# A change to a kernel

A Trainium2 kernel in raw Bass. Each change is traced through the code before it is run; then its result is given, and at the end why.

## The inputs

From the reference program:

~~~python
D_MODEL = 2048
BATCH = 1
SEQ = 256
DEPTH = 2
N_MIXERS = 2
SSD_EXPAND = 2
D_INNER = SSD_EXPAND * D_MODEL
HEAD_DIM = 64
N_HEADS = D_INNER // HEAD_DIM
N_GROUPS = 8
HEADS_PER_GROUP = N_HEADS // N_GROUPS
D_STATE = 128
CONV_WIDTH = 5
CHUNK = 128
D_BC = N_GROUPS * D_STATE
D_XBC = D_INNER + 2 * D_BC
D_IN_PROJ = D_INNER + D_XBC + 2 * N_HEADS
DT_MIN = 1e-3
DT_MAX = 1e-1
A_INIT_MIN = 1.0
A_INIT_MAX = 16.0
POOL_WINDOWS = (2, 4, 8, 16)
N_POOL_GROUPS = len(POOL_WINDOWS)
POOL_GROUP_DIM = D_MODEL // N_POOL_GROUPS
D_FF = 4 * D_MODEL
DEEPNORM_ALPHA = (2.0 * DEPTH) ** 0.25
DEEPNORM_BETA = (8.0 * DEPTH) ** -0.25
LN_EPS = 1e-5
RMS_EPS = 1e-5
N_SSD_LAYERS = (DEPTH + 1) // 2
N_POOL_LAYERS = DEPTH // 2
kernel_name = "bidir_ssd_pool_hybrid_deepnorm"
_drawn_inputs = setup_inputs
def setup_inputs(seed: int = 0) -> dict:
    key = jax.random.key(seed)
    ks = jax.random.split(key, 20)
    f32 = jnp.float32
    nrm = lambda k, shape: jax.random.normal(k, shape, f32)
    x = nrm(ks[0], (BATCH, SEQ, D_MODEL))
    ssd_in_proj = nrm(ks[1], (N_SSD_LAYERS, D_MODEL, D_IN_PROJ)) * D_MODEL ** -0.5
    ssd_conv_w = nrm(ks[2], (N_SSD_LAYERS, CONV_WIDTH, 1, D_XBC)) * CONV_WIDTH ** -0.5
    ssd_conv_b = 0.01 * nrm(ks[3], (N_SSD_LAYERS, D_XBC))
    u_dt = jax.random.uniform(ks[4], (N_SSD_LAYERS, 2, N_HEADS), f32)
    dt0 = jnp.exp(u_dt * (math.log(DT_MAX) - math.log(DT_MIN)) + math.log(DT_MIN))
    dt0 = jnp.maximum(dt0, 1e-4)
    ssd_dt_bias = dt0 + jnp.log(-jnp.expm1(-dt0))
    ssd_A_log = jnp.log(jax.random.uniform(ks[5], (N_SSD_LAYERS, 2, N_HEADS), f32, A_INIT_MIN, A_INIT_MAX))
    ssd_D = 1.0 + 0.1 * nrm(ks[6], (N_SSD_LAYERS, N_HEADS))
    ssd_norm_w = 1.0 + 0.1 * nrm(ks[7], (N_SSD_LAYERS, D_INNER))
    ssd_out_proj = nrm(ks[8], (N_SSD_LAYERS, D_INNER, D_MODEL)) * (D_INNER ** -0.5 * DEEPNORM_BETA)
    pool_w = nrm(ks[9], (N_POOL_LAYERS, N_POOL_GROUPS, POOL_GROUP_DIM, POOL_GROUP_DIM)) * (POOL_GROUP_DIM ** -0.5 * DEEPNORM_BETA)
    pool_b = 0.01 * nrm(ks[10], (N_POOL_LAYERS, N_POOL_GROUPS, POOL_GROUP_DIM))
    pool_scale = 1.0 + 0.1 * nrm(ks[11], (N_POOL_LAYERS, D_MODEL))
    mlp_w1 = nrm(ks[12], (DEPTH, D_MODEL, D_FF)) * D_MODEL ** -0.5
    mlp_w2 = nrm(ks[13], (DEPTH, D_FF, D_MODEL)) * (D_FF ** -0.5 * DEEPNORM_BETA)
    ln_mix_g = 1.0 + 0.1 * nrm(ks[14], (DEPTH, D_MODEL))
    ln_mix_b = 0.01 * nrm(ks[15], (DEPTH, D_MODEL))
    ln_ffn_g = 1.0 + 0.1 * nrm(ks[16], (DEPTH, D_MODEL))
    ln_ffn_b = 0.01 * nrm(ks[17], (DEPTH, D_MODEL))
    return {"x": x, "ssd_in_proj": ssd_in_proj, "ssd_conv_w": ssd_conv_w, "ssd_conv_b": ssd_conv_b,
            "ssd_dt_bias": ssd_dt_bias, "ssd_A_log": ssd_A_log, "ssd_D": ssd_D, "ssd_norm_w": ssd_norm_w,
            "ssd_out_proj": ssd_out_proj, "pool_w": pool_w, "pool_b": pool_b, "pool_scale": pool_scale,
            "mlp_w1": mlp_w1, "mlp_w2": mlp_w2, "ln_mix_g": ln_mix_g, "ln_mix_b": ln_mix_b,
            "ln_ffn_g": ln_ffn_g, "ln_ffn_b": ln_ffn_b}
def setup_inputs(seed=0):
    import zlib
    import numpy as np
    out = dict(_drawn_inputs(seed))
    spreads = {}
    factors = {'ssd_conv_b': 8.0, 'ssd_D': 2.688, 'pool_b': 8.0, 'ln_mix_b': 3.93, 'ln_ffn_b': 4.138}
    for name, (base, spread) in spreads.items():
        noise = np.random.default_rng([zlib.crc32(name.encode()), seed]).standard_normal(out[name].shape)
        drawn = base * np.exp(spread * noise) if base else spread * noise
        out[name] = __import__('jax').numpy.asarray(drawn.astype(out[name].dtype))
    for name, factor in factors.items():
        out[name] = (out[name] * factor).astype(out[name].dtype)
    return out
~~~

## The kernel

This version passes the check below. Parts that the changes do not touch are left out, as marked.

~~~python
from contextlib import ExitStack
import concourse.bass as bass
from concourse import mybir
F32 = mybir.dt.float32
F32R = mybir.dt.float32r
ALU = mybir.AluOpType
ACT = mybir.ActivationFunctionType
P = 128
DM = 2048
T = 256
TT = T // P
DEPTH = 2
# ... lines 13 to 25 left out
CK = 8
CHUNKS = DFF // (CK * P)
# ... lines 28 to 35 left out
class Pos:
    def __init__(self, base, step=0, loop=None):
        self.base, self.step, self.loop = base, step, loop
    def __add__(self, k):
        return Pos(self.base + k, self.step, self.loop)
    def times(self, k):
        return Pos(self.base * k, self.step * k, self.loop)
    def half(self):
        assert self.step % 2 == 0
        return Pos(self.base // 2, self.step // 2, self.loop)
    def slot(self, n):
        assert self.step % n == 0
        return self.base % n
    @property
    def n(self):
        return self.base if self.loop is None else self.loop * self.step + self.base
# ... lines 52 to 55 left out
def wait(eng, sem, pos):
    if pos.loop is None and pos.base <= 0:
# ... lines 58 to 64 left out
Q_SSD, S_SSD = Q_P1 + 2, S_P1 + 16
Q_D3, S_D3 = Q_SSD + 3 * 8, S_SSD + 3 * 48
Q_M0, S_M0 = Q_D3 + 8, S_D3 + 16
Q_POOL, S_POOL = Q_M0 + 4 + 2 * (CHUNKS - 1), S_M0 + 32 * CHUNKS
Q_M1, S_M1 = Q_POOL + 4, S_POOL + 8
# ... lines 70 to 73 left out
def build(nc, a, out):
    with ExitStack() as ctx:
# ... lines 76 to 85 left out
        hT = [sb("hTh", [P, CK, T], F32R), sb("hTl", [P, CK, T], F32R)]
# ... lines 87 to 185 left out
        def alt_bank(i, n):
            return Bank(alt[i], alt_free[i], alt_full[i], n, n + 1, n + 1)
# ... lines 188 to 198 left out
        def add_f(eng, g, u):
            t, hh = u // 2, u % 2
            for d in range(2):
                src = f_rows[d, bass.ds(g.times(HPG).n + 4 * hh, 4), t * P:(t + 1) * P]
                eng.dma_start(unit[u][:, d], src.partition_broadcast(P), accum_op=ALU.add).then_inc(f_in[u], 16)
# ... lines 204 to 206 left out
        def _(sp):
# ... lines 208 to 214 left out
            def load_down(s, w, row, n, subs=CK // SUBK):
                for i in range(subs):
                    load(s + i, w[:, bass.ds(row + SUBK * i, SUBK), n * NB:(n + 1) * NB])
            def load_mlp(s0, layer):
                with sp.Fori(0, CHUNKS) as c:
                    s = Pos(s0, 32, c)
                    for j in range(2):
                        for i in range(KT // SUBK):
                            load(s + (8 * j + i), w1[layer][:, SUBK * i:SUBK * (i + 1), bass.ds(c * (CK * P) + j * NB, NB)])
                    for n in range(4):
                        load_down(s + (16 + 4 * n), w2[layer], c * CK, n)
# ... lines 226 to 240 left out
            with sp.Fori(0, 3) as c:
# ... lines 242 to 244 left out
                for n in range(4):
                    load_down(s + (16 + 4 * n), out_w, c * CK, n)
                load_in(s + 32, c * (2 * NB) + (XS0 + 3 * NB))
                load_in(s + 40, c * (2 * NB) + 3 * NB)
            for half in range(2):
                for n in range(4):
                    load_down(Pos(S_D3 + 8 * half + 2 * n), out_w, 3 * CK + 4 * half, n, 2)
            load_mlp(S_M0, 0)
            for g in range(4):
                for i in range(2):
                    load(Pos(S_POOL + 2 * g + i), pool_w[g][:, SUBK * i:SUBK * (i + 1), :])
# ... lines 256 to 266 left out
        def _(pe):
            def rows(t):
                return slice(t * P, (t + 1) * P)
            def products(lhs, kts, t, q, s, first, last):
                bk = bank(q)
                if first:
                    wait(pe, bk.free[t], bk.need)
                dst = bk.tiles[t][:]
                for i, kt in enumerate(kts):
# ... lines 276 to 279 left out
                    end = last and i == len(kts) - 1
                    pe.matmul(dst, lhs[1][:, kt, rows(t)], hi, start=first and i == 0, stop=False)
# ... lines 282 to 300 left out
            def down(q, s, after=none, kts=range(CK), n=0):
                for t in range(TT):
                    products(hT, kts, t, q, s, True, True)
                    after(2 * n + t)
            def turn_x(first, t, ready, quarters=range(4)):
                for i in quarters:
                    u = first + 4 * t + i
                    ready(t, i)
                    wait(pe, tr_lo, Pos(u - 1))
                    for k in range(CT):
                        mm = pe.transpose(tb[u % 2][:, k * P:(k + 1) * P],
                                          x[:, t, (CT * i + k) * P:(CT * i + k + 1) * P], ident[:])
                    mm.then_inc(tr_done, 1)
            def by_tiles(lhs, groups, amid=None):
                for t in range(TT):
                    for j, (q, s, kts) in enumerate(groups):
                        if t == 1 and j == len(groups) - 1 and amid is not None:
                            n = len(kts) // 2 if len(kts) > 4 else 0
                            if n:
                                products(lhs, kts[:n], t, q, s, True, False)
                            amid()
                            products(lhs, kts[n:], t, q, s + n // SUBK, n == 0, True)
                        else:
                            products(lhs, kts, t, q, s, True, True)
            def wide_renewed(q, s, first, ready):
                turn_x(first, 0, ready, (2, 3))
                products(xT, range(0, 8), 0, q, s, True, False)
                pe.wait_ge(tr_lo, first + 3)
                products(xT, range(8, 12), 0, q, s + 4, False, False)
                turn_x(first, 1, ready, (0, 1))
                products(xT, range(12, 16), 0, q, s + 6, False, True)
                turn_x(first, 1, ready, (2, 3))
                products(xT, range(0, 8), 1, q, s, True, False)
                pe.wait_ge(tr_lo, first + 8)
# ... lines 335 to 449 left out
            with pe.Fori(0, 3) as c:
# ... lines 451 to 455 left out
                pe.wait_ge(gy_lo, ge.times(4).n)
                for n in range(4):
                    down(q + (2 + n), s + (16 + 4 * n), lambda k: chain(ge, 4 + k), n=n)
                wide(q + 6, s + 32)
                wide_z(q + 7, s + 40, go, ge)
            def x_ready(i):
                def ready(t, j):
                    if t == 0 and j == 3:
                        pe.wait_ge(t0_gain_q3, i + 1)
                    else:
                        pe.wait_ge(ln_vec[t], LN_BASE[t][i] + 8 + j)
                return ready
            g7 = Pos(7)
            pe.wait_ge(gy_lo, 4 * 7)
            def last_ssd(k):
                if LAST_SSD.get(k, 7) < 7:
                    chain(g7, LAST_SSD[k])
                if k == 5:
                    turn_gy(g7)
# ... lines 475 to 482 stand in the diff
                    wait(pe, lo_ready, s + (i + 1))
                    for m in range(CT):
                        for j in range(SUBK):
                            pe.matmul(up_banks[u.slot(2)][m][:], whi[:, slot, j, m * P:(m + 1) * P],
                                      xT_both[:, SUBK * i + j].rearrange("p m n -> p (m n)"),
                                      start=i == 0 and j == 0, stop=False)
                    for m in range(CT):
                        for j in range(SUBK):
                            kt = SUBK * i + j
                            end = kt == KT - 1
                            mm = pe.matmul(up_banks[u.slot(2)][m][:, 0:T], wlo[:, slot, j, m * P:(m + 1) * P],
                                           xT[0][:, kt, :], start=False, stop=end)
                        if m == CT - 1:
                            mm.then_inc(w_used, 1)
                        elif end:
                            mm.then_inc(up_full, 1)
            def first_chunk(q, s, u, n, first_group):
                wide_renewed(q, s, *first_group)
                wide(q + 1, s + 8, lambda k: turn_h(u, k) if k < TT else None)
                for t in range(TT):
                    pe.wait_ge(h_lo[t], (u + 1).n)
                    products(hT, range(0, 4), t, q + 2, s + 16, True, False)
                    turn_h(u + 1, t)
                for t in range(TT):
                    pe.wait_ge(h_lo[t], (u + 2).n)
                    products(hT, range(4, 8), t, q + 2, s + 18, False, True)
                down(q + 3, s + 20)
                for i in range(2):
                    down(alt_bank(i, n), s + (24 + 4 * i))
            def mlp_chunk(q, s, u, n, last=False):
                for p in (q, q + 1):
                    for t in range(TT):
                        pe.wait_ge(acc_free[p.slot(2)][t], p.half().n)
                up(u, s)
                for i in range(2):
                    for t in range(TT):
                        pe.wait_ge(alt_free[i][t], n.n)
                up(u + 1, s + 8)
                pe.wait_ge(up_lo, (u.times(2) + 2).n)
                for t in range(TT):
                    products(hT, range(0, 4), t, q, s + 16, True, False)
                pe.wait_ge(up_lo, (u.times(2) + 4).n)
# ... lines 525 to 535 stand in the diff
                with pe.Fori(0, CHUNKS - 2) as c:
                    mlp_chunk(Pos(q0 + 4, 2, c), Pos(s0 + 32, 32, c), Pos(v0, 2, c), Pos(n0 + 1, 1, c))
                mlp_chunk(Pos(q0 + 2 + 2 * last), Pos(s0 + 32 * last), Pos(v0 + 2 * (last - 1)), Pos(n0 + last), last=True)
            mlp(Q_M0, S_M0, 0, 0, 0)
            def pool_x(g):
                if g < 3:
                    pe.wait_ge(ln_vec[0], LN_BASE[0][1] + 8 + g)
                else:
                    pe.wait_ge(t0_gain_q3, 2)
                pe.wait_ge(ln_act[1], 4 + g + 1)
                halo = WINDOWS[-1] // 2
                for u in (2 * g, 2 * g + 1):
                    pe.wait_ge(tr_lo, 8 + u - 3)
                    for k in range(2):
                        ch = 2 * u + k
                        lhs = [x[:, t, ch * P:(ch + 1) * P] for t in range(TT)]
                        col = k * T
                        pe.matmul(mix[u % 4][:, col:col + P + halo], lhs[0], bands[:, g, 0, 0:P + halo],
                                  start=True, stop=False)
# ... lines 555 to 565 left out
            pool_groups = [(Pos(Q_POOL + g), Pos(S_POOL + 2 * g), range(4 * g, 4 * g + 4)) for g in range(4)]
            for g, (q, s, kts) in enumerate(pool_groups):
# ... lines 568 to 570 left out
                products(xT, kts, 0, q, s, True, True)
            for q, s, kts in pool_groups[:3]:
                products(xT, kts, 1, q, s, True, True)
            turn_x(16, 0, x_ready(2), (0, 1))
            q, s, kts = pool_groups[3]
            products(xT, kts, 1, q, s, True, True)
            mlp(Q_M1, S_M1, 1, 2, 16)
        @block.scalar
        def _(act):
            def split_hi(s):
                r = s.slot(RAW)
                act.wait_ge(raw_in[r], Pos(16 * (s.base // RAW + 1), 16 * s.step // RAW, s.loop).n)
                wait(act, w_used, s + (1 - RING))
                act.copy(whi[:, s.slot(RING)], raw[:, r]).then_inc(hi_ready, 1)
            def none(k):
                pass
            def blocks(s, n, subs, after=none, done=0):
                for b in range(n):
                    for i in range(subs):
                        if subs * b + i >= done:
                            split_hi(s + (subs * b + 4 + i))
                    for t in range(TT):
                        after(2 * b + t)
# ... lines 594 to 601 left out
            def hi_x(first, t, quarters=range(4)):
                for i in quarters:
                    u = first + 4 * t + i
                    act.wait_ge(tr_done, u + 1)
                    for k in range(CT):
                        kt = CT * i + k
                        hi = act.activation(xT[0][:, kt, t * P:(t + 1) * P], tb[u % 2][:, k * P:(k + 1) * P],
                                            ACT.Identity, bias=lnb[:, first // 16, kt:kt + 1])
# ... lines 610 to 628 left out
            def next_masks(g, units):
                if g.loop is None and g.base == NG - 1:
# ... lines 631 to 634 left out
            def gy_high(g):
                act.wait_ge(gy_tr, (g + 1).n)
                for k in range(CT):
                    w = normw[:, bass.ds(g.times(CT).n + k, 1)]
                    act.activation(hT[0][:, CT * g.slot(2) + k, :], sbk[k // 2][:, (k % 2) * T:(k % 2 + 1) * T],
                                   ACT.Copy, scale=w).then_inc(gy_hi, 1)
            def chain(g, k, zq=None, z_end=None):
# ... lines 642 to 658 left out
                elif k == 3:
# ... lines 660 to 662 left out
                    split_hi(z_end + 4)
                    split_hi(z_end + 5)
# ... lines 665 to 686 left out
            def xs_group(q, s, g, prior=None, prior_z=None, done=0):
                def after(k):
# ... lines 689 to 691 left out
                    if k == 3:
                        split_hi(s + 12)
                        split_hi(s + 13)
                    if prior is not None:
                        chain(prior, 4 + k, prior_z)
                    if k == 3:
                        wait(act, off_done, g.times(2))
                        pj_evac(q, s + 8, 1)
                        split_hi(s + 14)
                        split_hi(s + 15)
                blocks(s, 2, 4, after, done)
            def z_group(q, s, g, before):
# ... lines 704 to 706 left out
                for i in range(4):
                    split_hi(s + (8 + i))
# ... lines 709 to 734 left out
            for c in range(4):
                act.wait_ge(xt_in[c], 16)
                act.copy(xT[0][:, CT * c:CT * (c + 1), :], xt_raw[:, CT * c:CT * (c + 1), :]).then_inc(xt_hi, 1)
                split_hi(Pos(S_B0 + 2 * c))
                split_hi(Pos(S_B0 + 2 * c + 1))
            for i in range(4):
                split_hi(Pos(S_DT + i))
            for t in range(TT):
                pj_evac(Pos(Q_B0), Pos(S_B0 + 8), t)
                split_hi(Pos(S_DT + 4 + 2 * t))
                split_hi(Pos(S_DT + 5 + 2 * t))
            split_hi(Pos(S_DT + 8))
            split_hi(Pos(S_DT + 9))
            act.wait_ge(eps_set, 1)
            def narrow_group(k, q, s):
# ... lines 750 to 771 left out
                blocks(s, 2, 4, after, done=4)
                for i in range(4):
                    split_hi(s + (12 + i))
# ... lines 775 to 778 left out
            xs_group(Pos(Q_P1), Pos(S_P1), Pos(1), Pos(0), Pos(Q_P0 + 1), done=2)
            z_group(Pos(Q_P1 + 1), Pos(S_P1 + 8), Pos(1), Pos(0))
            with act.Fori(0, 3) as c:
                q, s = Pos(Q_SSD, 8, c), Pos(S_SSD, 48, c)
                gl, ge, go = Pos(1, 2, c), Pos(2, 2, c), Pos(3, 2, c)
                xs_group(q, s, ge, gl, q + -1, done=2)
                z_group(q + 1, s + 8, ge, gl)
                blocks(s + 16, 4, 4, lambda k: chain(ge, 4 + k, q + 1), done=2)
                xs_group(q + 6, s + 32, go)
                z_group(q + 7, s + 40, go, ge)
            blocks(Pos(S_D3), 4, 2, lambda k: chain(Pos(7), LAST_SSD[k], Pos(Q_D3 - 1)) if k in LAST_SSD else None,
                   done=2)
            gy_high(Pos(7))
            blocks(Pos(S_D3 + 8), 2, 2)
            def norm(i, t):
                act.wait_ge(ln_vec[t], LN_BASE[t][i] + 5)
                act.activation(mv[:, t, 2:3], mv[:, t, 1:2], ACT.Sqrt, bias=eps[:]).then_inc(ln_root[t], 1)
                act.wait_ge(ln_vec[t], LN_BASE[t][i] + 7)
                for j in range(4):
                    cs = slice(j * NB, (j + 1) * NB)
                    act.activation(x[:, t, cs], x[:, t, cs], ACT.Identity, bias=mv[:, t, 4:5],
                                   scale=mv[:, t, 3:4]).then_inc(ln_act[t], 1)
            def quick_norm(i):
                act.wait_ge(ln_vec[1], LN_BASE[1][i] + 5)
                act.activation(mv[:, 1, 2:3], mv[:, 1, 1:2], ACT.Sqrt, bias=eps[:]).then_inc(ln_root[1], 1)
# ... lines 804 to 816 stand in the diff
                norm(i, 1)
                split_hi(s + 6)
                split_hi(s + 7)
                hi_x(first, 1)
            def hidden(q, s_end, u, t):
                out_of_psum(q, t, s_end, hr[:, t, :], ACT.Relu)
                act.wait_ge(acc_free[q.slot(2)][t], (q.half() + 1).n)
                act.activation(hr[:, t, :], hr[:, t, :], ACT.Square).then_inc(squared, 1)
            def hi_h(u, t):
                act.wait_ge(h_tr[t], (u + 1).n)
                kt = CT * u.slot(2)
                act.copy(hT[0][:, kt:kt + CT, t * P:(t + 1) * P],
                         tb[t][:].rearrange("p (k n) -> p k n", k=CT)).then_inc(h_hi[t], 1)
            def first_chunk(q, s, u):
                hidden(q, s + 8, u, 0)
                for i in range(4):
                    split_hi(s + (8 + i))
                hidden(q, s + 8, u, 1)
                def second(k):
# ... lines 836 to 839 left out
                blocks(s + 8, 2, 4, second)
                for t in range(TT):
                    for i in range(2):
                        split_hi(s + (20 + 2 * t + i))
                    hi_h(u + 1, t)
                blocks(s + 20, 3, 4)
# ... lines 846 to 849 left out
                    else:
                        act.wait_ge(w_used, s_end.n)
                    act.copy(low[:, m, :], up_banks[u.slot(2)][m][:, T:2 * T]).then_inc(up_low, 1)
            def hi_up(u):
                for h in range(2):
                    kt = CT * u.slot(2) + 2 * h
                    act.wait_ge(up_sq, (u.times(2) + (h + 1)).n)
                    act.copy(hT[0][:, kt:kt + 2, :], hr_up[:, 2 * h:2 * h + 2, :]).then_inc(up_hi, 1)
            def mlp_chunk(s, u, last=False):
                blocks(s, 2, 4)
                low_up(u, s + 8)
                for i in range(2):
                    split_hi(s + (12 + i))
                hi_up(u)
                for i in range(6):
                    split_hi(s + (14 + i))
                low_up(u + 1, s + 16)
                split_hi(s + 20)
                hi_up(u + 1)
# ... lines 869 to 875 stand in the diff
                with act.Fori(0, CHUNKS - 2) as c:
# ... lines 877 to 887 stand in the diff
                cs = slice(j * NB, (j + 1) * NB)
                act.wait_ge(ln_vec[1], LN_BASE[1][1] + 7 + j)
                act.activation(x[:, 1, cs], x[:, 1, cs], ACT.Copy, scale=mv[:, 1, 3:4]).then_inc(ln_act[1], 1)
            def hi_pool(g):
                for u in (2 * g, 2 * g + 1):
                    act.wait_ge(tr_done, 8 + u + 1)
                    act.copy(xT[0][:, 2 * u:2 * u + 2, :],
                             mix[u % 4][:].rearrange("p (k n) -> p k n", k=2)).then_inc(tr_hi, 1)
            hi_pool(0)
            split_hi(Pos(S_POOL + 4))
            split_hi(Pos(S_POOL + 5))
            hi_pool(1)
            hi_pool(2)
            split_hi(Pos(S_POOL + 6))
            split_hi(Pos(S_POOL + 7))
            hi_pool(3)
            renew_x(2, Pos(S_M1), 16)
            mlp(Q_M1, S_M1, 1)
            norm(3, 0)
            quick_norm(3)
        @block.vector
        def _(dve):
            def split_lo(s):
                r, slot = s.slot(RAW), s.slot(RING)
                dve.wait_ge(hi_ready, (s + 1).n)
                dve.tensor_tensor(wlo[:, slot], raw[:, r], whi[:, slot].bitcast(F32), ALU.subtract).then_inc(lo_ready, 1)
            def none(k):
                pass
            def blocks(s, n, subs, after=none, done=0):
                for b in range(n):
                    for i in range(subs):
                        if subs * b + i >= done:
                            split_lo(s + (subs * b + 4 + i))
                    for t in range(TT):
                        after(2 * b + t)
# ... lines 923 to 927 left out
            def lo_of(dst, src, hi, done):
                dve.tensor_tensor(dst, src, hi.bitcast(F32), ALU.subtract).then_inc(done, 1)
            def lo_x(first, t, i):
                u = first + 4 * t + i
                dve.wait_ge(tr_hi, u + 1)
                for k in range(CT):
                    kt, ts = CT * i + k, slice(t * P, (t + 1) * P)
                    lo = dve.scalar_tensor_tensor(xT[1][:, kt, ts], tb[u % 2][:, k * P:(k + 1) * P],
                                                  lnb[:, first // 16, kt:kt + 1], xT[0][:, kt, ts].bitcast(F32),
                                                  ALU.add, ALU.subtract)
                lo.then_inc(tr_lo, 1)
            def add_x(q, s_end, t, n, first=False, norm=False):
                full(q, t, s_end)
                bk = bank(q)
                cs, free = slice(n * NB, (n + 1) * NB), bk.free[t]
                if first:
                    dve.scalar_tensor_tensor(x[:, t, cs], x[:, t, cs], ALPHA, bk.tiles[t][:],
                                             ALU.mult, ALU.add).then_inc(free, 1)
                else:
                    dve.tensor_tensor(x[:, t, cs], x[:, t, cs], bk.tiles[t][:], ALU.add).then_inc(free, 1)
                if norm:
                    dve.wait_ge(free, bk.emptied.n)
                    stats(t, n)
            def stats(t, n):
                dve.bn_stats(bst[:, t, n, :], x[:, t, n * NB:(n + 1) * NB]).then_inc(ln_vec[t], 1)
            def down(q, s, n, after=none, subs=4, first=False, norm=False, done=0):
                def both(t):
                    add_x(q, s + subs, t, n, first, norm)
                    after(2 * n + t)
                blocks(s, 1, subs, both, done)
# ... lines 958 to 960 left out
            def convolve(k, ch):
                dve.wait_ge(cvin_full, (k.times(2) + 2).n)
                n = k.times(TAPS * CT)
                for tap in range(TAPS):
                    for j in range(CT):
                        w = convw[:, bass.ds(ch.n + j, 1), tap]
                        src = cvin[:, j, tap:tap + T]
                        if tap == 0:
                            dve.tensor_scalar(cv[:, j, :], src, w, convb[:, bass.ds(ch.n + j, 1)],
                                              ALU.mult, ALU.add).then_inc(tap_done, 1)
                        else:
                            dve.wait_ge(tap_done, (n + (CT * (tap - 1) + j + 1)).n)
                            dve.scalar_tensor_tensor(cv[:, j, :], src, w, cv[:, j, :],
                                                     ALU.mult, ALU.add).then_inc(tap_done, 1)
            def gy_low(g):
                for k in range(CT):
# ... lines 977 to 979 left out
                    dve.scalar_tensor_tensor(hT[1][:, kt, :], sbk[k // 2][:, (k % 2) * T:(k % 2 + 1) * T], w,
                                             hT[0][:, kt, :].bitcast(F32), ALU.mult, ALU.subtract).then_inc(gy_lo, 1)
            def weigh_scores(g, u):
                t, n = u // 2, g.times(4) + (u + 1)
                dve.wait_ge(e_exp, n.times(2).n)
                dve.tensor_tensor(unit[u][:, 0], unit[u][:, 0], unit[u][:, 1], ALU.add).then_inc(m_part, 1)
# ... lines 986 to 989 left out
            def add_off(g, t):
# ... lines 991 to 997 left out
                dve.tensor_tensor(gy[:, o, :], gy[:, o, :], offw, ALU.add).then_inc(gy_off, 1)
            def chain(g, k):
# ... lines 1000 to 1002 left out
                elif k == 4:
# ... lines 1004 to 1006 left out
                    dve.tensor_tensor(gy[:, 0, :], gy[:, 0, :], sbk[0][:], ALU.add).then_inc(gy_yd, 1)
# ... lines 1008 to 1010 left out
                elif k == 6:
                    dve.wait_ge(yd_done, (g.times(4) + 4).n)
                    dve.wait_ge(gy_off, (g.times(2) + 1).n)
                    dve.tensor_tensor(gy[:, 1, :], gy[:, 1, :], sbk[0][:], ALU.add).then_inc(gy_yd, 1)
# ... lines 1015 to 1028 left out
            def xs_group(s, prior=None, done=0):
                def after(k):
                    if k == 3:
                        split_lo(s + 12)
                        split_lo(s + 13)
                    if prior is not None:
                        chain(prior, 4 + k)
                    if k == 3:
                        split_lo(s + 14)
                        split_lo(s + 15)
                blocks(s, 2, 4, after, done)
            def z_group(s, g, before):
# ... lines 1041 to 1043 left out
                split_lo(s + 8)
                split_lo(s + 9)
                weigh_scores(g, 0)
                split_lo(s + 10)
                split_lo(s + 11)
                weigh_scores(g, 1)
                split_lo(s + 12)
                split_lo(s + 13)
            def dt_steps(k):
# ... lines 1053 to 1059 left out
                dve.tensor_scalar(dtw[:, 1, :], dtw[:, 0, :], 1.0, None, ALU.add).then_inc(dt_vec, 1)
                dve.wait_ge(dt_vec, 4)
                dve.tensor_scalar(dtw[:, 4, :], dtw[:, 1, :], -1.0, TINY, ALU.add, ALU.add).then_inc(dt_vec, 1)
# ... lines 1063 to 1066 left out
                dve.scalar_tensor_tensor(dtw[:, 3, :], dtw[:, 3, :], TINY, dtw[:, 4, :], ALU.add, ALU.mult).then_inc(dt_vec, 1)
# ... lines 1068 to 1070 left out
                dve.tensor_tensor(dtw[:, 2, :], dtw[:, 2, :], dtw[:, 3, :], ALU.add).then_inc(dt_vec, 1)
# ... lines 1072 to 1075 left out
                for t in range(TT):
                    for fwd in (True, False):
# ... lines 1078 to 1082 left out
                        dve.tensor_tensor_scan(f, one, a_, 0.0, ALU.mult, ALU.add).then_inc(f_ready, 1)
# ... lines 1084 to 1104 left out
            def quick_norm(i):
# ... lines 1106 to 1116 left out
                dve.scalar_tensor_tensor(mv[:, 1, 4:5], mv[:, 1, 0:1], -1.0, mv[:, 1, 3:4],
                                         ALU.mult, ALU.mult).then_inc(ln_vec[1], 1)
                for j in range(3):
                    cs = slice(j * NB, (j + 1) * NB)
                    if j > 0:
                        centre(j)
                        dve.wait_ge(ln_vec[1], LN_BASE[1][i] + 8 + j)
                    dve.scalar_tensor_tensor(x[:, 1, cs], x[:, 1, cs], mv[:, 1, 3:4], gb[:, 1, cs],
                                             ALU.mult, ALU.add).then_inc(x_norm[1], 1)
            def quick_gain():
                def centre(j):
                    cs = slice(j * NB, (j + 1) * NB)
                    dve.scalar_tensor_tensor(x[:, 1, cs], x[:, 1, cs], mv[:, 1, 0:1], gb[:, 0, cs],
                                             ALU.subtract, ALU.mult).then_inc(ln_vec[1], 1)
                mean_var(1, 1)
                dve.wait_ge(gb_in, 32 * 2)
                dve.wait_ge(ln_vec[1], LN_BASE[1][1] + 5)
                centre(0)
                dve.wait_ge(ln_root[1], 2)
# ... lines 1136 to 1142 stand in the diff
                if early:
                    adds[0](1)
                gains(i, 0, (0, 1))
                if early:
                    adds[1](1)
                gains(i, 0, (2,))
# ... lines 1149 to 1169 stand in the diff
            def lo_h(u, t):
                dve.wait_ge(h_hi[t], (u + 1).n)
                kt = CT * u.slot(2)
                part = (slice(None), slice(kt, kt + CT), slice(t * P, (t + 1) * P))
                lo_of(hT[1][part], tb[t][:].rearrange("p (k n) -> p k n", k=CT), hT[0][part], h_lo[t])
            def first_chunk(q, s, u, n, i):
                for i_ in range(4):
                    split_lo(s + (8 + i_))
                blocks(s + 8, 2, 4, lambda k: lo_h(u, k) if k < 2 else None)
                for t in range(TT):
                    for m in range(2):
                        split_lo(s + (20 + 2 * t + m))
                    lo_h(u + 1, t)
                for t in range(TT):
                    dve.wait_ge(x_norm[t], NORMED[t][i + 1])
                for t in range(TT):
                    add_x(q + 2, s + 20, t, 0, True)
                down(q + 3, s + 20, 1, first=True)
                for m in range(2):
                    down(alt_bank(m, n), s + (24 + 4 * m), 2 + m, first=True)
            def square_up(u):
                for m in range(CT):
                    src = up_banks[u.slot(2)][m]
                    dve.wait_ge(up_low, (u.times(CT) + (m + 1)).n)
                    dve.tensor_tensor(hr_up[:, m, :], src[:, 0:T], low[:, m, :], ALU.add).then_inc(up_free, 1)
# ... lines 1195 to 1198 left out
            def lo_up(u):
                for h in range(2):
                    kt = CT * u.slot(2) + 2 * h
                    dve.wait_ge(up_hi, (u.times(2) + (h + 1)).n)
                    lo_of(hT[1][:, kt:kt + 2, :], hr_up[:, 2 * h:2 * h + 2, :], hT[0][:, kt:kt + 2, :], up_lo)
            def mlp_chunk(q, s, u, n, last=False):
                blocks(s, 2, 4)
                square_up(u)
                for i in range(2):
                    split_lo(s + (12 + i))
                lo_up(u)
                for i in range(6):
                    split_lo(s + (14 + i))
                square_up(u + 1)
                split_lo(s + 20)
                lo_up(u + 1)
                for i in range(3):
                    split_lo(s + (21 + i))
                for t in range(TT):
# ... lines 1218 to 1229 stand in the diff
                u0, v0, n0, last = 2 * layer, 2 * (CHUNKS - 1) * layer, CHUNKS * layer, CHUNKS - 1
                first_chunk(Pos(q0), Pos(s0), Pos(u0), Pos(n0), 2 * layer)
                with dve.Fori(0, CHUNKS - 2) as c:
                    mlp_chunk(Pos(q0 + 4, 2, c), Pos(s0 + 32, 32, c), Pos(v0, 2, c), Pos(n0 + 1, 1, c))
                return mlp_chunk(Pos(q0 + 2 + 2 * last), Pos(s0 + 32 * last), Pos(v0 + 2 * (last - 1)), Pos(n0 + last), last=True)
            dve.memset(scores[:], 0.0).then_inc(scores_set, 1)
            dve.memset(eps[:], EPS).then_inc(eps_set, 1)
            for pair in range(2):
                for t in range(TT):
                    dve.sem_inc(acc_free[pair][t], 1)
            dve.sem_inc(acc_free[Q_DT % 2][1], 1)
            dve.sem_inc(acc_full[Q_DT % 2], 1)
            set_pads()
            for c in range(4):
                part = (slice(None), slice(CT * c, CT * (c + 1)))
                dve.wait_ge(xt_hi, c + 1)
                lo_of(xT[1][part], xt_raw[part], xT[0][part], xt_lo)
                split_lo(Pos(S_B0 + 2 * c))
                split_lo(Pos(S_B0 + 2 * c + 1))
            for i in range(8):
                split_lo(Pos(S_DT + i))
            dve.wait_ge(const_in, 16 * 7)
            dve.wait_ge(w_used, S_DT + 2)
            dve.tensor_scalar(dtv, acc[Q_DT % 2][0][:, 0:T], dtp[:, 0:1], None, ALU.add).then_inc(
                acc_free[Q_DT % 2][0], 1)
            split_lo(Pos(S_DT + 8))
            split_lo(Pos(S_DT + 9))
            dve.wait_ge(pad_set, 2)
            def narrow_group(k, s):
# ... lines 1259 to 1264 left out
                blocks(s, 2, 4, after, done=4)
                for i in range(4):
                    split_lo(s + (12 + i))
# ... lines 1268 to 1272 left out
            xs_group(Pos(S_P1), Pos(0), done=2)
            z_group(Pos(S_P1 + 8), Pos(1), Pos(0))
            dve.wait_ge(x_scaled, TT)
            with dve.Fori(0, 3) as c:
                q, s = Pos(Q_SSD, 8, c), Pos(S_SSD, 48, c)
                gl, ge, go = Pos(1, 2, c), Pos(2, 2, c), Pos(3, 2, c)
                xs_group(s, gl, done=2)
                z_group(s + 8, ge, gl)
                for n in range(4):
                    down(q + (2 + n), s + (16 + 4 * n), n, lambda k: chain(ge, 4 + k),
                         done=2 if n == 0 else 0)
                xs_group(s + 32)
                z_group(s + 40, go, ge)
            for n in (0, 1):
                down(Pos(Q_D3 + n), Pos(S_D3 + 2 * n), n,
                     lambda k: chain(Pos(7), LAST_SSD[k]) if k in LAST_SSD else None, 2, done=2 if n == 0 else 0)
            for i in range(2):
                split_lo(Pos(S_D3 + 8 + i))
            chain(Pos(7), 7)
            down(Pos(Q_D3 + 2), Pos(S_D3 + 4), 2, none, 2, done=2)
# ... lines 1293 to 1304 stand in the diff
                    dve.wait_ge(tr_hi, 8 + u + 1)
                    lo_of(xT[1][:, 2 * u:2 * u + 2, :], mix[u % 4][:].rearrange("p (k n) -> p k n", k=2),
                          xT[0][:, 2 * u:2 * u + 2, :], tr_lo)
            mean_var(1, 0)
# ... lines 1309 to 1317 stand in the diff
                full(q, t, Pos(S_POOL + 2 * g + 2))
                wait(dve, pool_added, Pos(4 * t + g))
                dve.tensor_tensor(ptmp, acc[q.slot(2)][t][:], psc[:, 0, cs], ALU.mult).then_inc(
                    acc_free[q.slot(2)][t], 1)
                dve.wait_ge(pool_bias, 2 * g + t + 1)
                dve.wait_ge(acc_free[q.slot(2)][t], (q.half() + 1).n)
                dve.scalar_tensor_tensor(x[:, t, cs], x[:, t, cs], ALPHA, ptmp, ALU.mult, ALU.add).then_inc(pool_added, 1)
                dve.wait_ge(pool_added, 4 * t + g + 1)
                stats(t, g)
# ... lines 1327 to 1334 stand in the diff
            for g in range(1, 4):
                pooled(g, 0)
            renew_x(2, Pos(S_M1), 16, [lambda t, g=g: pooled(g, t) for g in range(4)])
            adds = mlp(Q_M1, S_M1, 1)
            mean_var(3, 0)
            factors(3, 0)
            gains(3, 0)
            for add in adds:
                add(1)
            quick_norm(3)
        @block.gpsimd
        def _(pool):
            for dst, name in ((convw, "conv_w"), (convb, "conv_b"),
                              (normw, "norm_w")):
                pool.dma_start(dst[:], a[name]).then_inc(const_in, 16)
            pool.dma_start(dtp[:, 0:1], a["dt_bias"]).then_inc(const_in, 16)
            pool.dma_start(dtp[:, 1:2], a["a_log"]).then_inc(const_in, 16)
            pool.dma_start(lnb[:], a["ln_b_rows"]).then_inc(const_in, 16)
            pool.dma_start(dskip[:], a["d_skip"].partition_broadcast(P)).then_inc(const_in, 16)
# ... lines 1354 to 1405 left out
            def offsets(i, first):
                gain_q3(i)
                pool.wait_ge(tr_lo, first + 8)
                for t in range(TT):
                    for j in range(4):
                        cs = slice(j * NB, (j + 1) * NB)
                        pool.tensor_tensor(x[:, t, cs], x[:, t, cs], gb[:, 1, cs], ALU.add).then_inc(x_norm[t], 1)
# ... lines 1413 to 1422 left out
            pool.tensor_tensor(psc[:, 1, :], psc[:, 1, :], gb[:, 1, :], ALU.add).then_inc(bias_scaled, 1)
# ... lines 1424 to 1429 left out
            for g in range(4):
                pool.wait_ge(tr_done, 8 + 2 * g + 2)
                for t in range(TT):
                    cs = slice(g * NB, (g + 1) * NB)
                    pool.tensor_tensor(x[:, t, cs], x[:, t, cs], psc[:, 1, cs], ALU.add).then_inc(pool_bias, 1)
            offsets(2, 16)
            gain_q3(3)
            for j in range(4):
# ... lines 1438 to 1442 left out
                pool.tensor_tensor(x[:, 0, cs], x[:, 0, cs], gb[:, 1, cs], ALU.add).then_inc(x_norm[0], 1)
# ... lines 1444 to 1447 left out
            pool.tensor_tensor(x[:, 1, cs], x[:, 1, cs], gb[:, 1, cs], ALU.add).then_inc(x_norm_q3, 1)
# ... lines 1449 to 1485 left out
~~~

## The check

Each version is built for the chip and then run in the instruction-level simulator with its race detector on. The run must end, and the outputs must be finite and agree with the reference within bounds. A version can fail by a data race, a semaphore race, a deadlock, NaN or inf, wrong values, a read of memory that it has not written, or a refusal by the build. The simulator fills memory that was never written with NaN and refuses most reads of bytes that still belong to an earlier tile. The race detector takes semaphore waits and drains, with what follows from them, as order. Queue order serves between TensorE's matmuls and transposes, except in the row-tile case below; on another engine it does not order a compute instruction's write after an earlier compute instruction's read, whatever the distance. It also counts as data races, when nothing orders them, two engines on one PSUM bank and 32-partition quadrant, reads included; two matmuls from different row tiles of one tiling mode into one bank and quadrant; and two Pool instructions in which different Q7 cores both read or both write the same 16 partitions, the cores being counted from each operand's start partition. A wait on an engine's compute instruction covers its earlier compute instructions. Most reads of SBUF or PSUM bytes last written under another tensor's name are refused, padding included.

## Change 1, to the kernel above

~~~diff
--- before.py
+++ after.py
@@ -475,8 +475,10 @@
             for n in range(4):
                 down(Pos(Q_D3 + n), Pos(S_D3 + 2 * n), last_ssd, range(0, 4), n)
             pe.wait_ge(gy_lo, 4 * 8)
-            by_tiles(hT, [(Pos(Q_D3 + 4 + n), Pos(S_D3 + 8 + 2 * n), range(4, 8)) for n in range(4)],
-                     lambda: turn_x(0, 0, x_ready(0), (0, 1)))
+            for n in range(2):
+                down(Pos(Q_D3 + 4 + n), Pos(S_D3 + 8 + 2 * n), kts=range(4, 8))
+            by_tiles(hT, [(Pos(Q_D3 + 4 + n), Pos(S_D3 + 8 + 2 * n), range(4, 8)) for n in range(2, 4)])
+            turn_x(0, 0, x_ready(0), (0, 1))
             def up(u, s):
                 for i in range(KT // SUBK):
                     slot = (s + i).slot(RING)
@@ -525,11 +527,8 @@
                 for t in range(TT):
                     products(hT, range(4, 8), t, q, s + 18, False, True)
                 down(q + 1, s + 20)
-                if last:
-                    by_tiles(hT, [(alt_bank(i, n), s + (24 + 4 * i), range(CK)) for i in range(2)])
-                else:
-                    for i in range(2):
-                        down(alt_bank(i, n), s + (24 + 4 * i))
+                for i in range(2):
+                    down(alt_bank(i, n), s + (24 + 4 * i))
             def mlp(q0, s0, layer, i, first):
                 u0, v0, n0, last = 2 * layer, 2 * (CHUNKS - 1) * layer, CHUNKS * layer, CHUNKS - 1
                 first_chunk(Pos(q0), Pos(s0), Pos(u0), Pos(n0), (first, x_ready(i)))
@@ -804,13 +803,15 @@
                 act.wait_ge(ln_vec[1], LN_BASE[1][i] + 8)
                 act.activation(x[:, 1, 3 * NB:], x[:, 1, 3 * NB:], ACT.Identity, bias=mv[:, 1, 4:5],
                                scale=mv[:, 1, 3:4]).then_inc(ln_act[1], 4)
-            def renew_x(i, s, first):
+            def renew_x(i, s, first, done=0):
                 norm(i, 0)
-                split_hi(s)
-                split_hi(s + 1)
+                if done == 0:
+                    split_hi(s)
+                    split_hi(s + 1)
                 hi_x(first, 0, (0, 1))
-                split_hi(s + 2)
-                split_hi(s + 3)
+                if done == 0:
+                    split_hi(s + 2)
+                    split_hi(s + 3)
                 hi_x(first, 0, (2, 3))
                 split_hi(s + 4)
                 split_hi(s + 5)
@@ -869,7 +870,7 @@
                 split_hi(s + 21)
                 for i in range(2):
                     split_hi(s + (22 + i))
-                blocks(s + 20, 2 if last else 3, 4)
+                blocks(s + 20, 3, 4)
             def mlp(q0, s0, layer):
                 v0, last = 2 * (CHUNKS - 1) * layer, CHUNKS - 1
                 first_chunk(Pos(q0), Pos(s0), Pos(2 * layer))
@@ -877,11 +878,11 @@
                     mlp_chunk(Pos(s0 + 32, 32, c), Pos(v0, 2, c))
                 mlp_chunk(Pos(s0 + 32 * last), Pos(v0 + 2 * (last - 1)), last=True)
             act.wait_ge(yd_done, 4 * NG)
-            renew_x(0, Pos(S_M0), 0)
+            for i in range(4):
+                split_hi(Pos(S_M0 + i))
+            renew_x(0, Pos(S_M0), 0, 4)
             mlp(Q_M0, S_M0, 0)
             norm(1, 0)
-            for i in range(4):
-                split_hi(Pos(S_POOL + i))
             act.wait_ge(ln_vec[1], LN_BASE[1][1] + 5)
             act.activation(mv[:, 1, 2:3], mv[:, 1, 1:2], ACT.Sqrt, bias=eps[:]).then_inc(ln_root[1], 1)
             for j in range(4):
@@ -1136,7 +1137,10 @@
                 dve.reciprocal(mv[:, 1, 3:4], mv[:, 1, 2:3]).then_inc(ln_vec[1], 1)
                 for j in range(1, 4):
                     centre(j)
-            def renew_x(i, s, first, adds):
+            def renew_x(i, s, first, adds, done=0):
+                def split(k):
+                    if k >= done:
+                        split_lo(s + k)
                 mean_var(i, 0)
                 factors(i, 0)
                 early = len(adds) > 2
@@ -1149,21 +1153,21 @@
                 for add in adds[2 if early else 0:-1]:
                     add(1)
                 lo_x(first, 0, 0)
-                split_lo(s)
+                split(0)
                 lo_x(first, 0, 1)
-                split_lo(s + 1)
-                split_lo(s + 2)
+                split(1)
+                split(2)
                 adds[-1](1)
                 mean_var(i, 1)
                 lo_x(first, 0, 2)
-                split_lo(s + 3)
-                split_lo(s + 4)
+                split(3)
+                split(4)
                 lo_x(first, 0, 3)
                 factors(i, 1)
-                split_lo(s + 5)
+                split(5)
                 gains(i, 1, (0, 1))
-                split_lo(s + 6)
-                split_lo(s + 7)
+                split(6)
+                split(7)
                 gains(i, 1, (2, 3))
                 for j in range(4):
                     lo_x(first, 1, j)
@@ -1218,12 +1222,11 @@
                     add_x(q, s + 20, t, 0, False, last)
                 down(q + 1, s + 20, 1, norm=last)
                 if last:
+                    down(alt_bank(0, n), s + 24, 2, norm=True)
                     for i in range(4):
-                        split_lo(s + (28 + i))
-                    adds = [lambda t, i=i: add_x(alt_bank(i, n), s + (28 + 4 * i), t, 2 + i, False, True) for i in range(2)]
-                    for add in adds:
-                        add(0)
-                    return adds
+                        split_lo(s + (32 + i))
+                    add_x(alt_bank(1, n), s + 32, 0, 3, False, True)
+                    return [lambda t: add_x(alt_bank(1, n), s + 32, t, 3, False, True)]
                 for i in range(2):
                     down(alt_bank(i, n), s + (24 + 4 * i), 2 + i)
             def mlp(q0, s0, layer):
@@ -1293,12 +1296,16 @@
             down(Pos(Q_D3 + 3), Pos(S_D3 + 6), 3, none, 2)
             gy_low(Pos(7))
             adds = [lambda t, n=n: add_x(Pos(Q_D3 + 4 + n), Pos(S_D3 + 10 + 2 * n), t, n, norm=True) for n in range(4)]
-            for n in range(4):
-                if n < 2:
-                    split_lo(Pos(S_D3 + 12 + 2 * n))
-                    split_lo(Pos(S_D3 + 13 + 2 * n))
+            for n in range(2):
+                split_lo(Pos(S_D3 + 12 + 2 * n))
+                split_lo(Pos(S_D3 + 13 + 2 * n))
                 adds[n](0)
-            renew_x(0, Pos(S_M0), 0, adds)
+                adds[n](1)
+            for i in range(4):
+                split_lo(Pos(S_M0 + i))
+            for n in range(2, 4):
+                adds[n](0)
+            renew_x(0, Pos(S_M0), 0, adds[2:], 4)
             adds = mlp(Q_M0, S_M0, 0)
             def lo_pool(g):
                 for u in (2 * g, 2 * g + 1):
@@ -1309,9 +1316,6 @@
             factors(1, 0)
             gains(1, 0)
             adds[0](1)
-            for i in range(2):
-                split_lo(Pos(S_POOL + i))
-            adds[1](1)
             quick_gain()
             def pooled(g, t):
                 q, cs = Pos(Q_POOL + g), slice(g * NB, (g + 1) * NB)
@@ -1327,8 +1331,9 @@
             dve.wait_ge(psc_in, 32)
             lo_pool(0)
             for g in range(1, 4):
-                split_lo(Pos(S_POOL + 2 * g))
-                split_lo(Pos(S_POOL + 2 * g + 1))
+                if g > 1:
+                    split_lo(Pos(S_POOL + 2 * g))
+                    split_lo(Pos(S_POOL + 2 * g + 1))
                 lo_pool(g)
                 if g == 2:
                     pooled(0, 0)
~~~

### Trace

1. The hunks, in the diff's order.
 - PE, D3 second half: `by_tiles` over four groups becomes `down` for n=0,1, then `by_tiles` for n=2,3, then `turn_x(0, 0, ..., (0, 1))`. It touches the `acc` pairs, `w_used` and `tb`.
 - PE `mlp_chunk`: the last chunk now uses `down` on both `alt` banks.
 - ACT `renew_x`: `done` skips the splits of s..s+3.
 - ACT `mlp_chunk`: `blocks(s + 20, 3, 4)` in every chunk.
 - ACT top level: S_M0..+3 are split before `renew_x(0, ...)`; the explicit S_POOL..+3 splits go.
 - DVE `renew_x`: `split(k)` is guarded by `done`.
 - DVE `mlp_chunk`, last: `down(alt_bank(0, n), ...)`, four splits at s+32.., and one returned add.
 - DVE D3: `adds[n](1)` moves early for n=0,1, S_M0..+3 are split, and `adds[2:]` is passed on.
 - DVE pool: the S_POOL+0,1 splits and `adds[1](1)` go; g=1 no longer splits +2,+3.

2. D3 on PE. Does each product find its bank free? Q_D3+4+n alternates between the two pairs, each with one tile per t. `down` n=0 and n=1 need the banks of Q_D3+2 and +3, which DVE empties in its preceding `down` calls. Group n=2 t=0 needs `adds[0](0)`, and t=1 needs `adds[0](1)`. Group n=3 needs `adds[1](0)` and `adds[1](1)`. All four are issued by DVE before it waits on any result of n=2, so no cycle forms there.

3. Low splits for D3. DVE has split S_D3+6,7 in `down` n=1, +8,+9 in the loop, and +10,+11 in `down(Q_D3+3)`. PE's `down` n=0 uses +8,+9 and n=1 uses +10,+11. DVE then splits +12,+13 before `adds[0]` and +14,+15 before `adds[1]`. `adds[0](1)` takes `s_end` S_D3+10, reachable from +8,+9 alone. `adds[1](1)` takes S_D3+12, reachable from +10,+11.

4. Early S_M0 splits. `split_hi` waits `wait(act, w_used, s + (1 - RING))`. The value of RING is left out; the old four-group `by_tiles` held S_D3+8..15 until t=1, so it is at least 8. At 8, S_M0+3 = S_D3+19 needs `w_used` S_D3+12, which is the end of n=1 t=1. DVE's `split_lo(Pos(S_M0 + i))` therefore asks only for work that step 3 has fed. ACT's wait on `yd_done` of 4*NG is an earlier PE product. A slot's low half is overwritten only after `hi_ready`, which carries ACT's `w_used` wait.

5. DVE `renew_x(0, ..., adds[2:], 4)`. `early = len(adds) > 2` is False, so `adds[0](1)` is n=2 t=1, before `lo_x(0,0,0)`, and `adds[-1](1)` is n=3 t=1. PE finishes both groups before `turn_x`, with their banks freed in step 2. The `x_ready` waits on `ln_vec[0]` are met by `mean_var`, `factors` and `gains`, all issued before `lo_x`. For t=1 the stats still come n=0,1,2,3 ahead of `mean_var(i, 1)`, so the `ln_vec[1]` counts hold. `split(4)` waits for ACT after `hi_x(0,0,(2,3))`. That needs transpose u=3, whose PE wait is `tr_lo` 2, from two `lo_x` calls already issued. No cycle there either.

6. Last chunk of layer 0. CHUNKS is 8192/1024 = 8 (DFF is D_FF in the reference), so s = S_M0+224. DVE splits s+4..s+23, then `down(q+1)` splits s+24..27, `down(alt_bank(0, n), s + 24, ...)` splits s+28..31, and the new loop splits s+32..35. Since `S_POOL = S_M0 + 32 * CHUNKS`, s+32..35 are S_POOL+0..3. ACT's three blocks from s+20 split s+24..35 as well. The later code splits S_POOL+4..7 on both engines: g=2,3 on DVE and the explicit calls on ACT. Eight pool splits match the eight pool loads. For s+35 at RING 8, `w_used` s+28 comes with `down` of alt 0. The one returned add fits `adds[0](1)`.

7. Last chunk of layer 1. Both layers go through `mlp`, which calls `mlp_chunk(..., last=True)`. Here s = S_M1+224, so s+32..35 = S_M1+256..259. Does any weight stand there? `load_mlp(s0, layer)` runs `Fori(0, CHUNKS)` with `Pos(s0, 32, c)`. Each pass makes 16 loads for w1 at s..s+15 and 16 for w2 at s+16..s+31. The highest index is S_M1+255. Nothing printed follows layer 1: no pool weights come after it, and its old last chunk stopped on both engines at s+31.

8. What ACT does there. `blocks(s + 20, 3, 4)` has b=0 splitting s+24..27, b=1 s+28..31, b=2 s+32..35. At b=2, i=0 it runs `split_hi(S_M1+256)`: `act.wait_ge(raw_in[r], Pos(16 * (s.base // RAW + 1), ...).n)`. With slot r filled once per RAW loads, that value needs load number S_M1+256. Load S_M1+255 is the last, so `raw_in[r]` stays 16 short. The old line, `2 if last else 3`, ended before that index.

9. Could a hidden load provide it? The call that loads layer 1 sits in the left-out SP lines 256 to 266, which the diff does not alter. The printed `load_mlp` bounds its own loads, and the old consumers never took index S_M1+256. An extra load would have had no reader. The printed lines give no increment for this wait.

10. Consequences. ACT never reaches `norm(3, 0)` or `quick_norm(3)`. DVE reaches `split_lo(s + 32)` after `down(alt_bank(0, n), ...)` and waits for `hi_ready` S_M1+257, which only ACT's blocked copy would give. It therefore never runs `add_x(alt_bank(1, n), s + 32, 0, 3, ...)`, and final normalisation and output cannot follow. The Trainium skill's hang page names this cause: an unsatisfiable semaphore wait.

11. Remaining place: PE's `down` on both alt banks in the last chunk. Its bank waits on `alt_free` were met in the previous chunk, and it uses s+24..31, all split. It finishes, which does not help ACT.

12. Weighing. The reordering at D3, the early S_M0 splits and the layer 0 to pool handover close by count. Layer 1's last chunk asks for four weight blocks beyond the final load, on every schedule and with no race needed. The forecast is a run that stops with ACT on `raw_in` and DVE on `hi_ready`.

Verdict before the run: it deadlocks (chance of passing: 4 in 100).

### Result

The version deadlocked.

~~~text
DeadlockException: Deadlock detected!
simulate(): machine quiescent with 21 timeline(s) still parked — deadlock:
  core 0 I-11939: parked on SemWait { wait: SyncWait { sync_type: semaphore, id: 104, ant_name: Some("hi_ready"), wait_mode: sem_ge_imm, wait_value: Some(747), wait_reg: None }, receive_overhead_ns: 7 }
  core 0 I-1196: parked on SemWait { wait: SyncWait { sync_type: semaphore, id: 153, ant_name: Some("x_norm0"), wait_mode: sem_ge_imm, wait_value: Some(9), wait_reg: None }, receive_overhead_ns: 0 }
  core 0 I-12197: parked on SemWait { wait: SyncWait { sync_type: semaphore, id: 151, ant_name: Some("ln_act0"), wait_mode: sem_ge_imm, wait_value: Some(16), wait_reg: None }, receive_overhead_ns: 35 }
[cut]
~~~

## Trying a fix

Steps 7 to 10 found it: `hi_ready` 747 is `split_lo` of index 746, which fits S_M1+256, likely as S_P1 is left out. `ln_act0` 16 needs `norm(3, 0)`. The message is cut. Both engines must skip the extra splits in layer 1 only.

~~~diff
--- before.py
+++ after.py
@@ -871,5 +871,5 @@
                 for i in range(2):
                     split_hi(s + (22 + i))
-                blocks(s + 20, 3, 4)
+                blocks(s + 20, 2 if last and s.base >= S_M1 else 3, 4)
             def mlp(q0, s0, layer):
                 v0, last = 2 * (CHUNKS - 1) * layer, CHUNKS - 1
@@ -1224,5 +1224,5 @@
                 if last:
                     down(alt_bank(0, n), s + 24, 2, norm=True)
-                    for i in range(4):
+                    for i in range(4 if s.base < S_M1 else 0):
                         split_lo(s + (32 + i))
                     add_x(alt_bank(1, n), s + 32, 0, 3, False, True)
~~~

Layer 1 now ends at S_M1+255 on both engines, so ACT reaches `norm(3, 0)`; layer 0 keeps its splits of S_POOL+0..3. The final chunk keeps the changed `down` order, with s+24..31 split and `stats` in order 0 to 3. The risk is a race or a wait in the left-out tail that the deadlock hid. The failed run had already come past layer 0 and the pool, so passing is likely. Chance of passing: 90 in 100.

The patched version passed the check.

The run confirms the cause: with both bounds at S_M1+255 the kernel ends and its outputs agree; the patched version was not run on a chip. The two hunks ran together, so neither is proven alone. The patch cures the fault, adds no wait and gives up no part of the change, since layer 0 still splits S_POOL+0 to +3 early. The link of 746 to S_M1+256 rests on the left-out S_P1, as the try says.

## Why change 1 failed

The deciding rule comes from the code: a wait needs an increment that some instruction makes, and splits past the last load have none. Before the change, ACT's `2 if last else 3` and DVE's last splits both stopped at s+31 in either layer. A chip would hang as well, because the Trainium skill's page on debugging hangs lists unsatisfiable semaphore waits as a cause.

The trace in hindsight. The forecast was right. Steps 7 and 8 decided it, and they hold: the loads end at S_M1+255 while ACT's third block asks for S_M1+256. Steps 4 and 6 counted at a RING of 8, which is not printed; by `s + (1 - RING)` a larger ring would ask for less of `w_used`. Steps 8 and 9 rested on the unseen SP lines and the fill order of `raw`. The printed part of the message does not show the `raw_in` wait. The patched version keeps the D3 reordering, the early S_M0 splits and the layer 0 handover, so the check raised nothing against them.

To carry over. When a helper shared by two layers starts prefetching blocks beyond its own chunk, compare its highest index with the last load for each caller, above all for the final layer, on both engines that split.
